# A change to a kernel

A Trainium2 kernel in Tile. Each change is traced through the code before it is run; then its result is given, and at the end why.

## The inputs

From the reference program:

~~~python
D_MODEL = 1024
BATCH = 1
SEQ = 1024
DEPTH = 2
HEAD_DIM = 64
A_WIDTH = D_MODEL // 2
A_HEADS = A_WIDTH // HEAD_DIM
CHUNK = 128
B_WIDTH = D_MODEL // 2
CONV_WIDTH = 31
IN_WIDTH = 2 * A_WIDTH + 2 * B_WIDTH
ATTN_HEADS = D_MODEL // HEAD_DIM
DILATED_PATTERNS = ((128, 1), (512, 4), (2048, 16))
BLOCK = 128
ROPE_THETA = 10000.0
D_FF = 2816
FFN_CONV_WIDTH = 3
EPS = 1e-6
NEG = -1e30
kernel_name = 'hybrid_gmlp_conformer_dilated_attn_block'
_drawn_inputs = setup_inputs
def setup_inputs(seed: int = 0) -> dict:
    key = jax.random.key(seed)
    keys = iter(jax.random.split(key, 32))
    n_even = (DEPTH + 1) // 2
    n_odd = DEPTH // 2
    f32 = jnp.float32
    def nrm(shape, scale):
        return jax.random.normal(next(keys), shape, f32) * scale
    def gain(shape):
        return 1.0 + nrm(shape, 0.02)
    return {
        'x': nrm((BATCH, SEQ, D_MODEL), 1.0),
        'even_norm_g': gain((n_even, D_MODEL)),
        'even_w_in': nrm((n_even, D_MODEL, IN_WIDTH), D_MODEL ** -0.5),
        'even_b_in': nrm((n_even, IN_WIDTH), 0.02),
        'even_v_ln_g': gain((n_even, A_WIDTH)),
        'even_v_ln_b': nrm((n_even, A_WIDTH), 0.02),
        'even_w_s': nrm((n_even, A_HEADS, CHUNK, CHUNK), CHUNK ** -0.5),
        'even_b_s': gain((n_even, A_HEADS, CHUNK)),
        'even_conv_w': nrm((n_even, CONV_WIDTH, B_WIDTH), CONV_WIDTH ** -0.5),
        'even_conv_b': nrm((n_even, B_WIDTH), 0.02),
        'even_conv_ln_g': gain((n_even, B_WIDTH)),
        'even_conv_ln_b': nrm((n_even, B_WIDTH), 0.02),
        'even_w_out': nrm((n_even, A_WIDTH + B_WIDTH, D_MODEL), (A_WIDTH + B_WIDTH) ** -0.5),
        'odd_norm_g': gain((n_odd, D_MODEL)),
        'odd_w_qkv': nrm((n_odd, D_MODEL, 3 * D_MODEL), D_MODEL ** -0.5),
        'odd_w_o': nrm((n_odd, D_MODEL, D_MODEL), D_MODEL ** -0.5),
        'ffn_norm_g': gain((DEPTH, D_MODEL)),
        'ffn_w_up': nrm((DEPTH, D_MODEL, 2 * D_FF), D_MODEL ** -0.5),
        'ffn_conv_w': nrm((DEPTH, FFN_CONV_WIDTH, 2 * D_FF), FFN_CONV_WIDTH ** -0.5),
        'ffn_conv_b': nrm((DEPTH, 2 * D_FF), 0.02),
        'ffn_w_down': nrm((DEPTH, D_FF, D_MODEL), D_FF ** -0.5),
        'final_norm_g': gain((D_MODEL,)),
    }
def setup_inputs(seed=0):
    import zlib
    import numpy as np
    out = dict(_drawn_inputs(seed))
    spreads = {}
    factors = {'even_norm_g': 3.247,
     'even_b_in': 3.333,
     'even_v_ln_g': 8.0,
     'even_v_ln_b': 8.0,
     'even_b_s': 6.438,
     'even_conv_b': 3.103,
     'even_conv_ln_g': 5.223,
     'even_conv_ln_b': 6.072,
     'odd_norm_g': 8.0,
     'ffn_norm_g': 3.229,
     'ffn_conv_b': 3.214,
     'final_norm_g': 2.74}
    for name, (base, spread) in spreads.items():
        noise = np.random.default_rng([zlib.crc32(name.encode()), seed]).standard_normal(out[name].shape)
        drawn = base * np.exp(spread * noise) if base else spread * noise
        out[name] = jnp.asarray(drawn.astype(out[name].dtype))
    for name, factor in factors.items():
        out[name] = (out[name] * factor).astype(out[name].dtype)
    return out
~~~

## The kernel

This version passes the check below. Parts that the changes do not touch are left out, as marked.

~~~python
from collections import deque
from contextlib import ExitStack
import numpy as np
import concourse.bass as bass
import concourse.tile as tile
from concourse import mybir
from concourse.masks import make_identity
from concourse._compat import with_exitstack
F32 = mybir.dt.float32
F32R = mybir.dt.float32r
AF = mybir.ActivationFunctionType
ALU = mybir.AluOpType
P = 128
D = 1024
S = 1024
NT = S // P
KT = D // P
HALF = 512
DEPTH = 2
AW = 512
NC4 = AW // P
A_HEADS = 8
CONV_W = 31
POOL_TAPS = (0, 10, 11, 19)
HD = 64
D_FF = 2816
NPAIR = D_FF // P
EPS = 1e-6
NEG = -1e30
O_GROUPS = ((0, 1, 2), (3, 4), (5, 6, 7))
# ... lines 31 to 36 left out
W_AT = 6
W_DELAY = 6
# ... lines 39 to 45 stand in the diff
        self.due = {}
        self.hooks = []
    def after(self, n, fn, late=0):
        self.due.setdefault(self.t + n, []).append((late, len(self.due), fn))
    def tick(self, n=1):
        for _ in range(n):
            self.t += 1
            for _, _, fn in sorted(self.due.pop(self.t, []), key=lambda e: e[0]):
                fn()
            for h in self.hooks:
                h()
    def until(self, cond):
        guard = 0
        while not cond():
            self.tick()
            guard += 1
            assert guard < 10000
# ... lines 63 to 65 left out
class Meter:
    def __init__(self, eng, fixed, per_elem):
        self.eng, self.fixed, self.per_elem = eng, fixed, per_elem
        self.backlog = 0.0
    def __getattr__(self, name):
        fn = getattr(self.eng, name)
        def call(*args, **kw):
            dst = kw["out"] if "out" in kw else args[name == "bn_stats"]
            n = 1
            for d in dst.shape[1:]:
                n *= d
            self.backlog += self.fixed + self.per_elem * n
            return fn(*args, **kw)
        return call
# ... lines 80 to 86 stand in the diff
    vec = Meter(nc.vector, 0.12, 1.06e-3)
    pool = Meter(nc.gpsimd, 0.12, 2.25e-3)
    tk.hooks.append(lambda: (vec.step(1.28), pool.step(1.3)))
# ... lines 90 to 97 stand in the diff
        tc.tile_pool(name="dpool", bufs=1, space=bass.MemoryType.DRAM))
    uid = [0]
    def nm(base):
        uid[0] += 1
        return f"{base}_{uid[0]}"
    def stile(shape=(P, D), dt=F32, name="s"):
# ... lines 104 to 111 stand in the diff
    nc.gpsimd.memset(mhalf, -0.5)
    def param(key, shape, l=None):
        t = cpool.tile(list(shape), F32, tag=key, name=nm(key))
        nc.sync.dma_start(t, io[key] if l is None else io[key][l])
# ... lines 116 to 118 left out
    def hi_of(hi, src):
        nc.scalar.copy(hi, src)
    def lo_of(lo, src, hi, eng=None):
        (eng or vec).tensor_tensor(lo, src, f32v(hi), op=ALU.subtract)
    def split(src, hi, lo, eng=None):
        hi_of(hi, src)
        lo_of(lo, src, hi, eng)
    class Weights:
        def __init__(self, groups):
            self.items = [s for g in groups for s in g]
            self.sizes = [len(g) for g in groups]
            self.gi = 0
            self.nf = 0
            self.raws = deque()
            self.parts = deque()
# ... lines 134 to 140 stand in the diff
        def split_next(self, now=False):
            if not self.raws:
                self.fetch()
# ... lines 144 to 151 stand in the diff
                self.fetch()
            if now:
# ... lines 154 to 157 left out
        def take(self, spread, delay=0):
            n = self.sizes[self.gi]
            self.gi += 1
            while len(self.parts) < n:
                self.split_next(True)
            ws = [self.parts.popleft() for _ in range(n)]
            if self.gi < len(self.sizes):
                left = self.sizes[self.gi] - len(self.parts)
                for i in range(left):
                    after(1 + delay + i * spread, self.split_next)
            return ws
    def mm3(out_ap, st, mv, first, last):
        nc.tensor.matmul(out_ap, st[0], mv[0], start=first, stop=False)
        nc.tensor.matmul(out_ap, st[0], mv[1], start=False, stop=False)
        nc.tensor.matmul(out_ap, st[1], mv[0], start=False, stop=last)
# ... lines 173 to 176 left out
    def inv_sqrt_newton(sm, v, y0, t, y):
# ... lines 178 to 184 left out
        vec.tensor_tensor(sm[:, y], sm[:, y0], sm[:, t], op=ALU.mult)
    def inv_sqrt(sm, v, y0, t, y):
        inv_sqrt_seed(sm, v, y0)
        inv_sqrt_newton(sm, v, y0, t, y)
    def load_gain(row):
# ... lines 190 to 206 stand in the diff
        nc.scalar.activation(xn, x_t, AF.Square, accum_out=sm[:, 0:1])
        def mean():
            vec.tensor_scalar(sm[:, 1:2], sm[:, 0:1], 1.0 / D, EPS,
                              op0=ALU.mult, op1=ALU.add)
# ... lines 211 to 221 left out
    def norm_tile(i, x_t, gb, hT, on_pool, start=False):
        st = {}
# ... lines 224 to 229 left out
        def d():
            st["ps"] = []
            for b in range(2):
                ps = bank("psn")
                for k in range(4):
                    ks = slice((4 * b + k) * P, (4 * b + k + 1) * P)
# ... lines 236 to 246 stand in the diff
            after(2, lambda: st["mean"](), 1)
            after(3, c)
# ... lines 249 to 253 left out
        after(3, c)
        after(4 + extra, d)
# ... lines 256 to 262 stand in the diff
                wlv = wl.rearrange("p (k c) -> p k c", k=KT)
                if q == 0:
# ... lines 265 to 271 stand in the diff
        if early:
            yield from first_half(hT, ws, outs)
# ... lines 274 to 288 stand in the diff
                        yield
    def drive(gen):
        for _ in gen:
            tick()
    def down_units(acts, ws, xs, then=None, to=None):
        to = to or xs
        n = len(ws)
        for i in range(NT):
            for t in range(2):
                sl = slice(t * HALF, (t + 1) * HALF)
                ps = bank("psd")
                for j in range(n):
                    ah, al = acts[j]
# ... lines 302 to 305 left out
                after(1, lambda i=i, sl=sl, ps=ps: vec.tensor_tensor(
                    to[i][:, sl], ps, xs[i][:, sl], op=ALU.add))
                yield
            if then is not None:
                after(1, lambda i=i: then(i))
    def down_group(*args, **kw):
# ... lines 312 to 318 stand in the diff
        def queue_conv(c, h):
            acc = stile(name="acc")
            accs.append(acc)
            nc.scalar.activation(acc, h, AF.Identity, bias=cb[:, c:c + 1],
                                 scale=cw[:, c, CONV_W - 1:CONV_W])
# ... lines 324 to 336 left out
                    t = stile(name="tap")
# ... lines 338 to 363 left out
            def done(n, t, c=c, outs=outs, st=st):
                if n != 1:
                    return
                sl = slice(t * HALF, (t + 1) * HALF)
                if t == 0:
                    st["sig"], st["h"] = stile(name="sig"), stile(name="h")
                nc.scalar.activation(st["sig"][:, sl], outs[(1, t)], AF.Sigmoid,
                                     bias=b_in[:, 12 + c:13 + c])
                vec.scalar_tensor_tensor(
                    st["h"][:, sl], outs[(0, t)], b_in[:, 8 + c:9 + c], st["sig"][:, sl],
                    op0=ALU.add, op1=ALU.mult)
                if t == 1:
                    queue_conv(c, st["h"])
# ... lines 377 to 415 left out
        weights.lo_eng = pool
        ws = weights.take(3)
# ... lines 418 to 431 stand in the diff
                    tick()
        slack[:] = [1.1, 1.5]
        wsT_r = stile([P, A_HEADS, P], name="wsr")
        nc.sync.dma_start(wsT_r, io["w_sT"])
# ... lines 436 to 443 left out
        def mix_pair(c):
# ... lines 445 to 463 left out
            def d():
                st["pt"] = []
                for t in range(2):
# ... lines 467 to 470 left out
                    st["pt"].append(pt)
            def e():
                u = us[c]
# ... lines 474 to 480 stand in the diff
            after(MIX_LAG + 2, b)
            after(MIX_LAG + 4, d)
            after(MIX_LAG + 5, e)
        for c in range(NC4):
            outs = {}
            def done(n, t, c=c, outs=outs):
                if t == 0:
                    us[c] = stile(name="u")
                sl = slice(t * HALF, (t + 1) * HALF)
                nc.scalar.activation(us[c][:, sl], outs[(0, t)], AF.Gelu_apprx_tanh,
                                     bias=b_in[:, c:c + 1])
                if t == 1:
                    mix_pair(c)
            drive(up_units(hT, weights.take(2), outs, done))
        weights.lo_eng = None
# ... lines 496 to 519 left out
            def rows(q):
                if q % 2 == 0:
                    st["yn"] = stile([P, 2, AW], name="yn")
                yns[q] = yn = st["yn"][:, q % 2, :]
                nc.scalar.activation(yn, st["ps"][q], AF.Identity,
                                     bias=sm[:, 32 + q:33 + q], scale=sm[:, 44 + q:45 + q])
# ... lines 526 to 559 left out
        def yb_hook():
            if not started and conv_finished():
                started.append(tk.t)
# ... lines 563 to 573 stand in the diff
        tk.until(lambda: len(ybs) == 4)
        tk.hooks.remove(background)
        tk.hooks.remove(yb_hook)
        def yb_view(c):
            def pick(part):
# ... lines 579 to 643 stand in the diff
        nc.gpsimd.dma_start(mask, io["mask"])
        nc.gpsimd.dma_start(cos, io["cos"])
        nc.gpsimd.dma_start(sin, io["sin"])
        sets = {}
        def project(raws, fins):
            ws = weights.take(4)
            outs = {}
            def done(n, t):
                nc.scalar.copy(raws[n]()[:, t * HALF:(t + 1) * HALF], outs[(n, t)])
                if t == 1:
                    fins[n]()
# ... lines 655 to 657 left out
            def get():
                if not box:
                    box.append(stile(name=name))
                return box[0]
            return get
        def rotate(raw, fin):
# ... lines 664 to 676 left out
            def hi():
                st["rh"] = stile(dt=F32R, name="rh")
                hi_of(st["rh"], raw())
            def lo():
                st["rl"] = stile(dt=F32R, name="rl")
                lo_of(st["rl"], raw(), st["rh"])
# ... lines 683 to 685 left out
            after(8, add)
# ... lines 687 to 701 stand in the diff
            fins = [lambda: rotate(rk, fin_k), lambda: rotate(rq, fin_q)]
# ... lines 703 to 759 left out
        JORDER = (3, 2, 0, 1)
        steps = [(hp, e, j, g) for hp in range(KT) for e in range(2) for j in JORDER
                 for g in range(j + 1)]
        first = {}
        for gi, (hp, e, j, g) in enumerate(steps):
# ... lines 765 to 768 left out
        for (hp, e, j), gi in first.items():
# ... lines 770 to 805 left out
        def value(hp, e, j, g):
# ... lines 807 to 820 left out
            if j in (2, 1) and g == j:
                if hp not in outs_o:
                    outs_o[hp] = stile(name="o")
                o = outs_o[hp][e * HD:(e + 1) * HD, half * HALF:(half + 1) * HALF]
                def ev():
                    vec.tensor_tensor(o, po[HD:P, :], o, op=ALU.add)
                    if e == 1 and j == 1:
# ... lines 828 to 834 stand in the diff
            st = {}
            def a():
                vec.reciprocal(ls, ls)
            def b():
                st["ps"] = bank("psl")
                nc.tensor.transpose(st["ps"][0:16, 0:P], ls, ident)
# ... lines 841 to 849 left out
            def f():
                vec.tensor_tensor(o, o, st["r"], op=ALU.mult)
                if hp < KT - 1:
                    nc.sync.dma_start(o_dram[hp], o)
                else:
                    o_split(hp, o)
            after(1, a)
            after(2, b)
            after(3, c)
# ... lines 859 to 870 stand in the diff
        def o_load(hp):
            ot = stile(name="ot")
            nc.sync.dma_start(ot, o_dram[hp])
            return ot
        def o_fetch(hp):
            ot = o_load(hp)
            after(12, lambda: o_split(hp, ot))
        xs = []
        def all_units():
            for hp in range(KT - 1):
                yield from prepare(hp)
            ots = {}
            for n, _ in enumerate(prepare(KT - 1)):
                if n >= 13 and n - 13 < len(O_GROUPS[0]):
                    ots[n - 13] = o_load(n - 13)
# ... lines 886 to 894 stand in the diff
            yield from down_units([o_acts[k] for k in O_GROUPS[0]], weights.take(4), xs)
        fill = all_units()
        n_units = 24
        state = {"done": 0, "want": 0.0, "end": False}
# ... lines 899 to 910 left out
        for gi in range(-LEAD, 0):
# ... lines 912 to 916 left out
        for gi, step in enumerate(steps):
# ... lines 918 to 932 left out
        for step in steps[-VLAG:]:
            feed(2 * per_tick)
            tick(2)
            value(*step)
        while not state["end"]:
            feed(1)
            tick()
# ... lines 940 to 991 stand in the diff
            xn = stile(name="xn")
            sm = smpool.tile([P, 8], F32, tag="sm", name=nm("sm"))
            for t, at in ((0, 0), (1, 5)):
                sl = slice(t * HALF, (t + 1) * HALF)
                nc.scalar.activation(xn[:, sl], x_t[:, sl], AF.Square,
# ... lines 997 to 1003 left out
            def fin():
                inv_sqrt_newton(sm, col(1), col(2), col(3), col(4))
                for t in range(2):
                    sl = slice(t * HALF, (t + 1) * HALF)
                    vec.scalar_tensor_tensor(xn[:, sl], x_t[:, sl], sm[:, 4:5], gb[:, sl],
                                             op0=ALU.mult, op1=ALU.mult)
                    nc.sync.dma_start(out[i * P:(i + 1) * P, sl], xn[:, sl])
# ... lines 1011 to 1016 stand in the diff
        xt = stile(name="x0")
# ... lines 1018 to 1024 stand in the diff
    b_in = param("b_in", [P, 16])
    cw = param("cw", [P, NC4, CONV_W])
    cb = param("cb", [P, NC4])
    clng = param("clng", [P, NC4])
    clnb = param("clnb", [P, NC4])
    bs = param("bs", [P, A_HEADS])
    for i in range(NT):
        after(i + 1 + (i >= 4), lambda i=i: norm_tile(i, xs[i], gb, hT, False, True))
    weights.lo_eng = pool
    for n in range(2):
# ... lines 1035 to 1058 stand in the diff
    cnt = ((d >= 0) & (d <= 128)).astype(np.int64)
    cnt += (d >= 0) & (d <= 512) & (d % 4 == 0)
    cnt += (d >= 0) & (d % 16 == 0)
    mask = np.where(cnt > 0, 8.0 * np.log(np.maximum(cnt, 1)), NEG).astype(np.float32)
# ... lines 1063 to 1072 left out
        lead = w.shape[:-2]
# ... lines 1074 to 1078 left out
    w_in = i["even_w_in"][0]
# ... lines 1080 to 1109 left out
    arrays, io = {}, {}
# ... lines 1111 to 1113 left out
        io[name] = nc.dram_tensor(f"in_{name}_dram", a.shape, mybir.dt.from_np(a.dtype),
                                  kind="ExternalInput").ap()
# ... lines 1116 to 1120 left out
~~~

## The check

Each version is built for the chip and then run in the instruction-level simulator with its race detector on. The run must end, and the outputs must be finite and agree with the reference within bounds. A version can fail by a data race, a semaphore race, a deadlock, NaN or inf, wrong values, a read of memory that it has not written, or a refusal by the build. The simulator fills memory that was never written with NaN and refuses most reads of bytes that still belong to an earlier tile. Tile gives a tile its slot at its first write; tiles of one tag take their slots in the order in which the code first writes them, while other ready work may be reordered; a deadlock over slots is found when the kernel is built. The race detector takes semaphore waits and drains, with what follows from them, as order. Queue order serves between TensorE's matmuls and transposes, except in the row-tile case below; on another engine it does not order a compute instruction's write after an earlier compute instruction's read, whatever the distance. It also counts as data races, when nothing orders them, two engines on one PSUM bank and 32-partition quadrant, reads included; two matmuls from different row tiles of one tiling mode into one bank and quadrant; and two Pool instructions in which different Q7 cores both read or both write the same 16 partitions, the cores being counted from each operand's start partition. A wait on an engine's compute instruction covers its earlier compute instructions. Most reads of SBUF or PSUM bytes last written under another tensor's name are refused, padding included.

## Change 1, to the kernel above

~~~diff
--- before.py
+++ after.py
@@ -39,7 +39,10 @@
 U_AHEAD = 16
 V_SLACK = [1.0, 0]
 LAST_RATE = 0.6
-ALL_PHASES = ("mix", "ffn0", "attn", "ffn1", "fin")
+H_TILES = 14
+S_TILES = 23
+D_TAIL = 4
+START_AT = 8
 class Ticker:
     def __init__(self):
         self.t = 0
@@ -80,7 +83,7 @@
     def step(self, us):
         self.backlog = max(0.0, self.backlog - us)
 @with_exitstack
-def block_kernel(ctx, tc, io, out, phases=ALL_PHASES):
+def block_kernel(ctx, tc, io, out):
     nc = tc.nc
     ctx.enter_context(tc.manual_schedule())
     tk = Ticker()
@@ -90,8 +93,8 @@
     after, tick = tk.after, tk.tick
     cpool = ctx.enter_context(tc.tile_pool(name="cpool", bufs=1))
     smpool = ctx.enter_context(tc.tile_pool(name="smpool", bufs=6))
-    bpool = ctx.enter_context(tc.tile_pool(name="bpool", bufs=4))
-    spool = ctx.enter_context(tc.tile_pool(name="spool", bufs=32))
+    hpool = ctx.enter_context(tc.tile_pool(name="hpool", bufs=H_TILES))
+    spool = ctx.enter_context(tc.tile_pool(name="spool", bufs=S_TILES))
     pspool = ctx.enter_context(
         tc.tile_pool(name="pspool", bufs=8, space=bass.MemoryType.PSUM))
     dpool = ctx.enter_context(
@@ -104,8 +107,14 @@
         return spool.tile(list(shape), dt, tag="s", name=nm(name))
     def bank(name="ps"):
         return pspool.tile([P, HALF], F32, tag="ps", name=nm(name))
-    def btile(shape, name):
-        return bpool.tile(list(shape), F32R, tag="big", name=nm(name))
+    def htile(shape=(P, 2, D), dt=F32R, name="h"):
+        return hpool.tile(list(shape), dt, tag="h", name=nm(name))
+    def hpair(shape, name):
+        t = htile([P, 2, int(np.prod(shape[1:]))], name=name)
+        if len(shape) == 2:
+            return t[:, 0, :], t[:, 1, :]
+        a, b = shape[1:]
+        return tuple(t[:, z, :].rearrange("p (a b) -> p a b", a=a, b=b) for z in range(2))
     ident = cpool.tile([P, P], F32, tag="ident", name="ident")
     make_identity(nc, ident)
     mhalf = cpool.tile([P, 4], F32, tag="mhalf", name="mhalf")
@@ -134,7 +143,7 @@
             self.lo_eng = None
         def fetch(self):
             if self.nf < len(self.items):
-                raw = spool.tile([P, D], F32, tag="wr", name=nm("wr"), bufs=3)
+                raw = stile(name="wr")
                 nc.sync.dma_start(raw, self.items[self.nf])
                 self.nf += 1
                 self.raws.append(raw)
@@ -144,8 +153,7 @@
             if not self.raws:
                 return
             raw = self.raws.popleft()
-            hi = stile(dt=F32R, name="wh")
-            lo = stile(dt=F32R, name="wl")
+            hi, lo = hpair([P, D], "w")
             hi_of(hi, raw)
             def low():
                 lo_of(lo, raw, hi, self.lo_eng)
@@ -190,17 +198,28 @@
         gb = stile(name="gb")
         nc.sync.dma_start(gb, io["norm_g"][row:row + 1, :].partition_broadcast(P))
         return gb
+    def operand(name):
+        return tuple(htile([P, 4, HALF], name=name + z) for z in "hl")
     class Normed:
-        def __init__(self):
-            self.parts = [(btile([P, KT, HALF], "hTh"), btile([P, KT, HALF], "hTl"))
-                          for _ in range(2)]
+        def __init__(self, raw=False):
+            self.blocks = {}
             self.done = [0, 0]
+            self.raw = {} if raw else None
+        def block(self, t, b):
+            if (t, b) not in self.blocks:
+                self.blocks[(t, b)] = operand("hT")
+            return self.blocks[(t, b)]
+        def at(self, t):
+            def pick(k, cs=slice(0, HALF)):
+                hi, lo = self.block(t, k // 4)
+                return hi[:, k % 4, cs], lo[:, k % 4, cs]
+            return pick
         def wait(self, t):
             tk.until(lambda: self.done[t] == 4)
-            return self.parts[t]
+            return self.at(t)
         def wait_tile(self, i):
             tk.until(lambda: self.done[i // 4] > i % 4)
-            return self.parts[i // 4]
+            return self.at(i // 4)
     def rms_start(x_t):
         xn = stile(name="xn")
         sm = smpool.tile([P, 8], F32, tag="sm", name=nm("sm"))
@@ -236,11 +255,15 @@
                     nc.tensor.transpose(ps[:, k * P:(k + 1) * P], st["xn"][:, ks], ident)
                 st["ps"].append(ps)
         def e():
-            hh, hl = hT.parts[i // 4]
             c0 = (i % 4) * P
+            if hT.raw is not None:
+                hT.raw[i] = stile([P, 2, HALF], name="xr")
             for b, ps in enumerate(st["ps"]):
+                hh, hl = hT.block(i // 4, b)
                 v = ps.rearrange("p (k t) -> p k t", k=4)
-                split(v, hh[:, 4 * b:4 * b + 4, c0:c0 + P], hl[:, 4 * b:4 * b + 4, c0:c0 + P])
+                split(v, hh[:, :, c0:c0 + P], hl[:, :, c0:c0 + P])
+                if hT.raw is not None:
+                    nc.scalar.copy(hT.raw[i][:, b, :], ps)
             hT.done[i // 4] += 1
         if start:
             after(1, a, 3)
@@ -256,7 +279,7 @@
         after(5 + extra, e)
     def first_half(hT, ws, outs):
         for q in range(2):
-            hh, hl = hT.wait_tile(2 * q + 1)
+            x = hT.wait_tile(2 * q + 1)
             cs = slice(q * 256, q * 256 + 256)
             for n, (wh, wl) in enumerate(ws):
                 whv = wh.rearrange("p (k c) -> p k c", k=KT)
@@ -265,7 +288,7 @@
                     outs[(n, 0)] = bank("psu")
                 for k in range(KT):
                     mm3(outs[(n, 0)][:, cs], (whv[:, k, :], wlv[:, k, :]),
-                        (hh[:, k, cs], hl[:, k, cs]), k == 0, k == KT - 1)
+                        x(k, cs), k == 0, k == KT - 1)
                     if k % 4 == 3:
                         yield
     def up_units(hT, ws, outs, done=None, early=False):
@@ -274,15 +297,14 @@
             for n in range(len(ws)):
                 after(1, lambda n=n: done(n, 0))
         for t in range(1 if early else 0, 2):
-            hh, hl = hT.wait(t)
+            x = hT.wait(t)
             for n, (wh, wl) in enumerate(ws):
                 whv = wh.rearrange("p (k c) -> p k c", k=KT)
                 wlv = wl.rearrange("p (k c) -> p k c", k=KT)
                 ps = bank("psu")
                 outs[(n, t)] = ps
                 for k in range(KT):
-                    mm3(ps, (whv[:, k, :], wlv[:, k, :]), (hh[:, k, :], hl[:, k, :]),
-                        k == 0, k == KT - 1)
+                    mm3(ps, (whv[:, k, :], wlv[:, k, :]), x(k), k == 0, k == KT - 1)
                     if k == KT - 1 and done is not None:
                         after(1, lambda n=n, t=t: done(n, t))
                     if k % 2 == 1:
@@ -312,7 +334,7 @@
         drive(down_units(*args, **kw))
     def tok_view(hi, lo):
         return (lambda i: hi[:, i * P:(i + 1) * P], lambda i: lo[:, i * P:(i + 1) * P])
-    def mix(x_src, hT, then):
+    def mix(x_src, hT, then, late):
         accs, pool_todo, conv_todo = [], deque(), deque()
         counts = {}
         slack = [1.1, 1.5]
@@ -418,14 +440,13 @@
         after(U_AHEAD, weights.split_next)
         slack[:] = V_SLACK
         for i in range(NT):
-            hh, hl = hT.wait(i // 4)
+            x = hT.wait(i // 4)
             cs = slice((i % 4) * P, (i % 4 + 1) * P)
             ps = bank("psv")
             for k in range(KT):
                 wh, wl = ws[k // 2]
                 sl = slice((k % 2) * AW, (k % 2 + 1) * AW)
-                mm3(ps, (hh[:, k, cs], hl[:, k, cs]), (wh[:, sl], wl[:, sl]),
-                    k == 0, k == KT - 1)
+                mm3(ps, x(k, cs), (wh[:, sl], wl[:, sl]), k == 0, k == KT - 1)
                 if k % 2 == 1:
                     if k == KT - 1:
                         v_chain(i, ps)
@@ -474,7 +495,7 @@
                 for t in range(2):
                     sl = slice(t * HALF, (t + 1) * HALF)
                     vec.tensor_tensor(u[:, sl], st["pt"][t], u[:, sl], op=ALU.mult)
-                yh, yl = stile(dt=F32R, name="yah"), stile(dt=F32R, name="yal")
+                yh, yl = hpair([P, S], "ya")
                 split(u, yh, yl)
                 yas[c] = tok_view(yh, yl)
             after(MIX_LAG + 1, a)
@@ -563,11 +584,10 @@
                 yb_chain(0)
                 after(4, lambda: yb_chain(1))
         tk.hooks.append(yb_hook)
-        xs = []
+        xb = [htile([P, 2, D], F32, "x") for _ in range(2)]
+        xs = [xb[i // 2][:, i % 2, :] for i in range(4)] + [stile(name="x") for _ in range(4)]
         for i in range(NT):
-            xt = stile(name="x")
-            nc.sync.dma_start(xt, x_src[i * P:(i + 1) * P, :])
-            xs.append(xt)
+            nc.sync.dma_start(xs[i], x_src[i * P:(i + 1) * P, :])
         for ks in ((0, 1), (2, 3)):
             tk.until(lambda: all(k in yas for k in ks))
             down_group([yas[k] for k in ks], weights.take(4), xs)
@@ -579,65 +599,288 @@
                 return lambda i: ybs[(i // 4, c // 2)][part][
                     :, c % 2, (i % 4) * P:(i % 4 + 1) * P]
             return pick(0), pick(1)
+        late()
         down_group([yb_view(k) for k in range(NC4)], weights.take(4), xs, then(xs))
-        return xs
-    def ffn_groups(l):
-        downs = [(0, 1, 2)] + [(j, j + 1) for j in range(3, NPAIR - 3, 2)]
-        downs.append(tuple(range(NPAIR - 3, NPAIR)))
-        g, d = [], 0
-        for j in range(NPAIR):
-            g.append(("u", (j,)))
-            if d < len(downs) - 2 and j == downs[d][-1] + 1:
-                g.append(("d", downs[d]))
-                d += 1
-        g += [("d", js) for js in downs[d:]]
-        return g
-    def ffn(l, xs, hT, then):
-        acts = {}
+    def act_dram(l):
+        return dpool.tile([NPAIR, P, S], F32, tag=f"act{l}", name=f"act{l}")
+    def build_t(hT, T):
+        def sums(i):
+            r0, r1 = hT.raw[i], hT.raw[i + 4]
+            ta, tb = stile([P, 2, HALF], name="ta"), stile([P, 2, HALF], name="tb")
+            pool.tensor_tensor(tb[:, 0, :], r1[:, 1, :], r1[:, 0, :], op=ALU.subtract)
+            vec.tensor_tensor(ta[:, 0, :], r1[:, 0, :], r0[:, 0, :], op=ALU.subtract)
+            vec.tensor_tensor(ta[:, 1, :], r1[:, 1, :], ta[:, 0, :], op=ALU.subtract)
+            vec.tensor_tensor(tb[:, 1, :], r0[:, 1, :], ta[:, 1, :], op=ALU.subtract)
+            T["raw", i] = {1: ta[:, 0, :], 2: ta[:, 1, :], 3: tb[:, 0, :], 4: tb[:, 1, :]}
+        def parts(i, m):
+            if m not in T:
+                T[m] = operand(f"t{m}")
+            hi, lo = T[m]
+            c = slice(i * P, (i + 1) * P)
+            v = T["raw", i][m].rearrange("p (k t) -> p k t", k=4)
+            split(v, hi[:, :, c], lo[:, :, c])
+        return sums, parts
+    def ffn_up(l, acts):
         fcw = param("fcw", [P, 2 * NPAIR, 3], l)
         fcb = param("fcb", [P, 2 * NPAIR], l)
-        def up_pair(j):
-            outs, ys = {}, {}
-            def done(n, t):
-                m = j + n * NPAIR
-                w = fcw[:, m, :]
-                if t == 0:
-                    ys[n] = stile(name="y")
-                y, ps = ys[n], outs[(n, t)]
-                o = t * HALF
-                nc.scalar.activation(y[:, o:o + HALF], ps, AF.Identity,
-                                     bias=fcb[:, m:m + 1], scale=w[:, 2:3])
-                for tap in (1, 0):
-                    s = 2 - tap
-                    if t == 1:
-                        vec.scalar_tensor_tensor(
-                            y[:, o:o + s], outs[(n, 0)][:, HALF - s:], w[:, tap:tap + 1],
-                            y[:, o:o + s], op0=ALU.mult, op1=ALU.add)
+        raws = {}
+        first = []
+        def fetch(j):
+            if j < NPAIR:
+                raws[j] = (stile(name="wr"), stile(name="wr"))
+                for n in range(2):
+                    src = io["w_up"][l, j + n * NPAIR].rearrange("p k c -> p (k c)")
+                    nc.sync.dma_start(raws[j][n], src)
+        def base(y, c, m, sl):
+            nc.scalar.activation(y[:, sl], c, AF.Identity, bias=fcb[:, m:m + 1],
+                                 scale=fcw[:, m, 2:3])
+        def taps(y, c, before, m, sl):
+            for tap in (1, 0):
+                s = 2 - tap
+                w = fcw[:, m, tap:tap + 1]
+                o = sl.start
+                if before is not None:
                     vec.scalar_tensor_tensor(
-                        y[:, o + s:o + HALF], ps[:, :HALF - s], w[:, tap:tap + 1],
-                        y[:, o + s:o + HALF], op0=ALU.mult, op1=ALU.add)
-                if t == 1 and n == 0:
-                    after(1, lambda: nc.scalar.activation(y, y, AF.Silu))
-                if t == 1 and n == 1:
-                    after(1, gate)
-            def gate():
-                vec.tensor_tensor(ys[1], ys[0], ys[1], op=ALU.mult)
-                after(1, finish)
-            def finish():
-                ph, pl = stile(dt=F32R, name="ph"), stile(dt=F32R, name="pl")
-                split(ys[1], ph, pl)
-                acts[j] = tok_view(ph, pl)
-            drive(up_units(hT, weights.take(3), outs, done))
-        groups = ffn_groups(l)
-        for gi, (kind, js) in enumerate(groups):
-            if kind == "u":
-                up_pair(js[0])
-            else:
-                tk.until(lambda: all(j in acts for j in js))
-                down_group([acts[j] for j in js], weights.take(3), xs,
-                           then(xs) if gi == len(groups) - 1 else None)
+                        y[:, o:o + s], before[:, HALF - s:], w, y[:, o:o + s],
+                        op0=ALU.mult, op1=ALU.add)
+                vec.scalar_tensor_tensor(
+                    y[:, o + s:o + HALF], c[:, :HALF - s], w, y[:, o + s:o + HALF],
+                    op0=ALU.mult, op1=ALU.add)
+        halves = (slice(0, HALF), slice(HALF, S))
+        class Conv:
+            def __init__(self, j):
+                self.j, self.y, self.c, self.n = j, {}, {}, 0
+            def put(self, n, t, c):
+                if n not in self.y:
+                    self.y[n] = stile(name="y")
+                m = self.j + n * NPAIR
+                self.c[(n, t)] = c
+                base(self.y[n], c, m, halves[t])
+                taps(self.y[n], c, self.c.get((n, 0)) if t else None, m, halves[t])
+                self.n += 1
+                if n == 0 and t == 1:
+                    after(1, lambda: nc.scalar.activation(self.y[0], self.y[0], AF.Silu))
+                if self.n == 4:
+                    after(2, self.gate)
+            def gate(self):
+                vec.tensor_tensor(self.y[1], self.y[0], self.y[1], op=ALU.mult)
+                after(1, lambda: nc.sync.dma_start(acts[self.j], self.y[1]))
+        def view(part):
+            return part.rearrange("p (k c) -> p k c", k=4)
+        def start():
+            fetch(0)
+            def part():
+                hi, lo = stile(dt=F32R, name="wh"), stile(dt=F32R, name="wl")
+                raw = raws[0][len(first)]
+                hi_of(hi, raw)
+                after(1, lambda hi=hi, lo=lo, raw=raw: lo_of(lo, raw, hi))
+                first.append((hi, lo))
+            after(START_AT, part)
+            after(START_AT + 2, part)
+            after(START_AT + 4, lambda: fetch(1))
+        def plain(hT):
+            tk.until(lambda: len(first) == 2 and 1 in raws)
+            cv, outs = Conv(0), {}
+            return up_units(hT, first, outs, lambda n, t: cv.put(n, t, outs[(n, t)]))
+        prep = {}
+        def split_s(src, shape=(P, 2, HALF)):
+            hi, lo = stile(shape, F32R, name="wh"), stile(shape, F32R, name="wl")
+            hi_of(hi, src)
+            after(1, lambda: lo_of(lo, src, hi))
+            return hi, lo
+        def plan(j, lead):
+            if j >= NPAIR:
+                return
+            o = prep[j] = {}
+            def two(t):
+                return t.rearrange("p (b c) -> p b c", b=2)
+            def gate_parts():
+                g = two(raws[j][0])
+                o["a1"] = split_s(g)
+            def sums():
+                g, v = two(raws[j][0]), two(raws[j][1])
+                s12, s4 = stile([P, 2, HALF], name="s12"), stile([P, 2, HALF], name="s4")
+                o["s12r"], o["s4r"] = s12, s4
+                pool.tensor_tensor(s12[:, 0, :], v[:, 0, :], v[:, 1, :], op=ALU.add)
+                pool.tensor_tensor(s12[:, 1, :], s12[:, 0, :], g[:, 0, :], op=ALU.subtract)
+                pool.tensor_tensor(v[:, 0, :], g[:, 0, :], v[:, 0, :], op=ALU.subtract)
+                pool.tensor_tensor(s4[:, 0, :], g[:, 1, :], s12[:, 1, :], op=ALU.subtract)
+            def s12_parts():
+                o["s12"] = split_s(o["s12r"])
+            def s3_parts():
+                o["s3"] = split_s(two(raws[j][1]))
+            def s4_parts():
+                hl = stile([P, 2, HALF], F32R, name="w4")
+                hi_of(hl[:, 0, :], o["s4r"][:, 0, :])
+                after(1, lambda: lo_of(hl[:, 1, :], o["s4r"][:, 0, :], hl[:, 0, :]))
+                o["s4"] = hl
+            after(max(1, lead - 6), gate_parts)
+            after(max(1, lead - 5), sums)
+            after(lead + 1, s12_parts)
+            after(lead + 5, s3_parts)
+            after(lead + 9, s4_parts)
+        def product(ps, a, b, first, last):
+            (ah, al), (bh, bl) = a, b
+            ah, al = view(ah), view(al)
+            for k in range(4):
+                st, mv = (ah[:, k, :], al[:, k, :]), (bh[:, k, :], bl[:, k, :])
+                f, e = first and k == 0, last and k == 3
+                nc.tensor.matmul(ps, st[0], mv[0], start=f, stop=False, skip_group_check=True)
+                nc.tensor.matmul(ps, st[0], mv[1], start=False, stop=False,
+                                 skip_group_check=True)
+                nc.tensor.matmul(ps, st[1], mv[0], start=False, stop=e, skip_group_check=True)
+                if k % 2 == 1:
+                    tick()
+        T = {}
+        tails = deque()
+        def pair(j, hT):
+            o = prep[j]
+            part = lambda key, e: (o[key][0][:, e, :], o[key][1][:, e, :])
+            cv = Conv(j)
+            b, a = bank("psb"), bank("psa")
+            sn = {}
+            def snap(key):
+                sn[key] = stile([P, HALF], name="sn")
+                nc.scalar.copy(sn[key], b)
+            product(b, part("a1", 0), hT.block(0, 0), True, True)
+            after(1, lambda: snap("p1"))
+            product(a, part("a1", 1), hT.block(0, 1), True, True)
+            def c11():
+                vec.tensor_tensor(a, a, sn["p1"], op=ALU.add)
+                after(1, lambda: cv.put(0, 0, a))
+            after(1, c11)
+            while tails:
+                tails.popleft()()
+            product(b, part("s12", 1), T[2], False, True)
+            after(1, lambda: snap("u2"))
+            c = bank("psc")
+            product(c, part("s12", 0), T[1], True, True)
+            product(b, part("s3", 0), T[3], False, True)
+            after(1, lambda: snap("u3"))
+            def c22():
+                e = bank("pse")
+                vec.tensor_tensor(e, c, sn["u3"], op=ALU.add)
+                sn["e"] = e
+            after(2, c22)
+            def c12():
+                vec.tensor_tensor(c, c, sn["u2"], op=ALU.add)
+                after(1, lambda: cv.put(0, 1, c))
+            def p4():
+                tk.until(lambda: "u3" in sn)
+                product(b, part("s3", 1), T[4], False, True)
+                after(1, lambda: cv.put(1, 0, b))
+                after(2, lambda: cv.put(1, 1, sn["e"]))
+            def p3():
+                tk.until(lambda: "e" in sn and "s4" in o)
+                hl = o["s4"]
+                product(c, (hl[:, 0, :], hl[:, 1, :]), hT.block(1, 1), False, True)
+                after(1, c12)
+            tails.extend((p4, p3))
+        def run(hT):
+            gen = plain(hT)
+            sums, parts = build_t(hT, T)
+            for _ in range(8):
+                next(gen)
+                tick()
+            plan(1, 8)
+            hT.wait(1)
+            for i in range(4):
+                after(1 + i, lambda i=i: sums(i))
+            for n, m in enumerate((2, 1, 3)):
+                for i in range(4):
+                    after(5 + 4 * n + i, lambda i=i, m=m: parts(i, m))
+            drive(gen)
+            for i in range(4):
+                after(9 + i, lambda i=i: parts(i, 4))
+            fetch(2)
+            for j in range(1, NPAIR):
+                plan(j + 1, 14)
+                after(4, lambda j=j: fetch(j + 2))
+                pair(j, hT)
+            return tails
+        return start, run
+    def ffn_down(l, acts, x_src, tails, then, late):
+        wd = io["w_down"][l]
+        w_raw, a_raw, w_op, a_op = {}, {}, {}, {}
+        xs = {}
+        def fetch(p, k):
+            if k % 2 == 0:
+                a_raw[(p, k)] = t = stile([P, 2, HALF], name="ar")
+                for z in range(2):
+                    nc.sync.dma_start(t[:, z, :], acts[k + z][:, p * HALF:(p + 1) * HALF])
+            w_raw[(p, k)] = t = stile(name="wr")
+            nc.sync.dma_start(t, wd[k * P:(k + 1) * P, :])
+        def part(p, k):
+            if k % 2 == 0:
+                hi, lo = (stile([P, 2, HALF], F32R, "a" + z) for z in "hl")
+                raw = a_raw.pop((p, k))
+                hi_of(hi, raw)
+                after(1, lambda hi=hi, lo=lo, raw=raw: lo_of(lo, raw, hi))
+                for z in range(2):
+                    a_op[(p, k + z)] = (hi[:, z, :], lo[:, z, :])
+            hi, lo = hpair([P, D], "w")
+            raw = w_raw.pop((p, k))
+            hi_of(hi, raw)
+            after(1, lambda hi=hi, lo=lo, raw=raw: lo_of(lo, raw, hi))
+            w_op[(p, k)] = (hi, lo)
+        steps = [(p, k) for p in range(2) for k in range(NPAIR)]
+        todo_f, todo_p = deque(steps), deque(steps)
+        def ahead(n_f, n_p, done):
+            while todo_f and len(steps) - len(todo_f) < done + n_f:
+                fetch(*todo_f.popleft())
+            while todo_p and len(steps) - len(todo_p) < done + n_p:
+                part(*todo_p.popleft())
+        def load_x(p):
+            for i in range(4 * p, 4 * p + 4):
+                xs[i] = stile(name="x")
+                nc.sync.dma_start(xs[i], x_src[i * P:(i + 1) * P, :])
+        def one(p, k, i, h, ps, first, last):
+            ah, al = a_op[(p, k)]
+            wh, wl = w_op[(p, k)]
+            c, sl = slice(i * P, (i + 1) * P), slice(h * HALF, (h + 1) * HALF)
+            mm3(ps, (ah[:, c], al[:, c]), (wh[:, sl], wl[:, sl]), first, last)
+        def finish(p, i, banks):
+            t = 4 * p + i
+            for h in range(2):
+                sl = slice(h * HALF, (h + 1) * HALF)
+                vec.tensor_tensor(xs[t][:, sl], banks[h], xs[t][:, sl], op=ALU.add)
+            after(1, lambda: f(t))
+        f = then(xs)
+        ahead(4, 0, 0)
+        ahead(4, 2, 0)
+        while tails:
+            tails.popleft()()
+        done = 0
+        for p in range(2):
+            banks = {}
+            lead = 4 if p == 0 else 0
+            order = []
+            if lead:
+                order += [(k, i) for ii in ((0, 1), (2, 3)) for k in range(lead) for i in ii]
+            tail = D_TAIL if p == 1 else 0
+            order += [(k, i) for k in range(lead, NPAIR - tail) for i in range(4)]
+            order += [(k, i) for i in range(4) for k in range(NPAIR - tail, NPAIR)]
+            seen = -1
+            for k, i in order:
+                if k > seen:
+                    seen = k
+                    if k == NPAIR // 2:
+                        load_x(p)
+                    if p == 1 and k == NPAIR - D_TAIL:
+                        late()
+                    n = p * NPAIR + k
+                    ahead(n and 5 or 4, 0, n)
+                    ahead(0, 3, n)
+                    tk.until(lambda: (p, k) in w_op)
+                if i not in banks:
+                    banks[i] = [bank("psd") for _ in range(2)]
+                for h in range(2):
+                    one(p, k, i, h, banks[i][h], k == 0, k == NPAIR - 1)
+                tick()
+                if k == NPAIR - 1:
+                    after(1, lambda p=p, i=i, b=banks[i]: finish(p, i, b))
         return xs
-    def attention(x_dram, hT, then):
+    def attention(x_dram, hT, then, late):
         o_dram = dpool.tile([KT, P, S], F32, tag="o_dram", name="o_dram")
         l_dram = dpool.tile([KT, 16, P], F32, tag="l_dram", name="l_dram")
         mask, cos, sin = (stile(name=k) for k in ("mask", "cos", "sin"))
@@ -687,15 +930,17 @@
             after(9, hi)
             after(10, lo)
             after(11, lambda: fin(st["rh"], st["rl"]))
-        def stack(top, bot, e):
-            t = stile(dt=F32R, name="st")
+        def stack(top, bot, e, t=None):
+            t = stile(dt=F32R, name="st") if t is None else t
             nc.sync.dma_start(f32v(t[0:HD, :]), f32v(top[e * HD:(e + 1) * HD, :]))
             nc.sync.dma_start(f32v(t[HD:P, :]), f32v(bot[e * HD:(e + 1) * HD, :]))
             return t
         def prepare(hp):
             sets[hp] = {}
             def fin_k(kh, kl):
-                sets[hp]["k"] = [(stack(kh, kh, e), stack(kl, kl, e)) for e in range(2)]
+                k2 = [hpair([P, S], "k") for _ in range(2)]
+                sets[hp]["k"] = [(stack(kh, kh, e, k2[e][0]), stack(kl, kl, e, k2[e][1]))
+                                 for e in range(2)]
             def fin_q(qh, ql):
                 sets[hp]["q"] = [stack(qh, ql, e) for e in range(2)]
             rk, rq, rv = lazy("rk"), lazy("rq"), lazy("rv")
@@ -828,7 +1073,6 @@
                         finish_pair(hp)
                 after(1, lambda: nc.scalar.copy(o, po[0:HD, :]))
                 after(2, ev)
-        o_parts = []
         def finish_pair(hp):
             o = outs_o.pop(hp)
             ls = lsum[hp]
@@ -859,12 +1103,7 @@
             after(4, d)
             after(9, f)
         def o_split(hp, o):
-            if hp < 4:
-                if hp == 0:
-                    o_parts.append((btile([P, 4, S], "oh"), btile([P, 4, S], "ol")))
-                oh, ol = (t[:, hp, :] for t in o_parts[0])
-            else:
-                oh, ol = stile(dt=F32R, name="oh"), stile(dt=F32R, name="ol")
+            oh, ol = hpair([P, S], "o")
             split(o, oh, ol, pool if hp < KT - 1 else None)
             o_acts[hp] = tok_view(oh, ol)
         o_acts = {}
@@ -886,9 +1125,9 @@
                 if n >= 19 and n - 19 < len(O_GROUPS[0]):
                     o_split(n - 19, ots[n - 19])
                 yield
-            xb = [bpool.tile([P, 4, D], F32, tag="big", name=nm("x")) for _ in range(2)]
+            xb = [htile([P, 2, D], F32, "x") for _ in range(4)]
             for i in range(NT):
-                xs.append(xb[i // 4][:, i % 4, :])
+                xs.append(xb[i // 2][:, i % 2, :])
                 after(1, lambda i=i: nc.sync.dma_start(xs[i], x_dram[i * P:(i + 1) * P, :]))
             while any(k not in o_acts for k in O_GROUPS[0]):
                 yield "wait"
@@ -940,52 +1179,39 @@
         xn = [stile(name="x") for _ in range(NT)]
         for n, ks in enumerate(O_GROUPS[1:]):
             tk.until(lambda: all(k in o_acts for k in ks))
+            if ks is O_GROUPS[-1]:
+                late()
             down_group([o_acts[k] for k in ks], weights.take(4), xs if n == 0 else xn,
                        then(xn) if ks is O_GROUPS[-1] else None, to=xn)
         return xn
     def rows(w, ks):
         return [w[k * P:(k + 1) * P, :] for k in ks]
-    groups = []
-    for ph in phases:
-        if ph == "mix":
-            w_in = [io["w_in"][m].rearrange("p k c -> p (k c)") for m in range(16)]
-            groups += [[w_in[8 + c], w_in[12 + c]] for c in range(NC4)]
-            groups += [[io["w_v"][k] for k in range(4)]]
-            groups += [[w_in[c]] for c in range(NC4)]
-            groups += [rows(io["w_out"], ks) for ks in ((0, 1), (2, 3), (4, 5, 6, 7))]
-        elif ph in ("ffn0", "ffn1"):
-            l = int(ph[3])
-            for kind, js in ffn_groups(l):
-                if kind == "u":
-                    groups.append([io["w_up"][l, m].rearrange("p k c -> p (k c)")
-                                   for m in (js[0], NPAIR + js[0])])
-                else:
-                    groups.append(rows(io["w_down"][l], js))
-        elif ph == "attn":
-            for hp in range(KT):
-                kqv = [io["w_qkv"][m].rearrange("p k c -> p (k c)")
-                       for m in (KT + hp, hp, 2 * KT + hp)]
-                groups += [kqv[:2], kqv[2:]] if hp == 0 else [[w] for w in kqv]
-            groups += [rows(io["w_o"], ks) for ks in O_GROUPS]
-    weights = Weights(groups)
-    x_dram = dpool.tile([S, D], F32, tag="x_dram", name="x_dram")
-    order = [ph for ph in phases if ph != "fin"]
+    def mix_groups():
+        w_in = [io["w_in"][m].rearrange("p k c -> p (k c)") for m in range(16)]
+        g = [[w_in[8 + c], w_in[12 + c]] for c in range(NC4)]
+        g += [[io["w_v"][k] for k in range(4)]]
+        g += [[w_in[c]] for c in range(NC4)]
+        return g + [rows(io["w_out"], ks) for ks in ((0, 1), (2, 3), (4, 5, 6, 7))]
+    def attn_groups():
+        g = []
+        for hp in range(KT):
+            kqv = [io["w_qkv"][m].rearrange("p k c -> p (k c)")
+                   for m in (KT + hp, hp, 2 * KT + hp)]
+            g += [kqv[:2], kqv[2:]] if hp == 0 else [[w] for w in kqv]
+        return g + [rows(io["w_o"], ks) for ks in O_GROUPS]
     gain_row = {"mix": 0, "attn": 1, "ffn0": 2, "ffn1": 3}
-    def norm_into(ph, spill):
+    x_drams = {ph: dpool.tile([S, D], F32, tag=f"x_{ph}", name=f"x_{ph}")
+               for ph in ("ffn0", "attn", "ffn1")}
+    def norm_into(ph):
         gb = load_gain(gain_row[ph])
-        hT = Normed()
+        hT = Normed(ph.startswith("ffn"))
         def then(xs):
             def f(i):
                 norm_tile(i, xs[i], gb, hT, i < NORM_POOL)
-                if spill:
-                    nc.sync.dma_start(x_dram[i * P:(i + 1) * P, :], xs[i])
+                nc.sync.dma_start(x_drams[ph][i * P:(i + 1) * P, :], xs[i])
             return f
         return hT, then
     def final(xs):
-        if "fin" not in phases:
-            def g(i):
-                nc.sync.dma_start(out[i * P:(i + 1) * P, :], xs[i])
-            return g
         gb = load_gain(4)
         def f(i):
             x_t = xs[i]
@@ -1011,6 +1237,7 @@
             after(1, mean)
             after(2, fin)
         return f
+    weights = Weights(mix_groups())
     hT = Normed()
     xs = []
     for i in range(NT):
@@ -1018,7 +1245,7 @@
         nc.sync.dma_start(xt, io["x"][i * P:(i + 1) * P, :])
         xs.append(xt)
         if i == 0:
-            gb = load_gain(gain_row[order[0]])
+            gb = load_gain(gain_row["mix"])
         if i == 3:
             weights.fetch()
             weights.fetch()
@@ -1035,24 +1262,33 @@
         after(W_AT + n, lambda: weights.split_next(True), n)
     tk.until(lambda: hT.done[0] >= 2 and len(weights.parts) == 2)
     weights.lo_eng = None
-    for n, ph in enumerate(order):
-        nxt = order[n + 1] if n + 1 < len(order) else None
-        if nxt is None:
-            then = final
-        else:
-            box = {}
-            def then(xs, nxt=nxt, box=box):
-                box["hT"], mk = norm_into(nxt, nxt == "attn")
-                return mk(xs)
-        if ph == "mix":
-            xs = mix(io["x"], hT, then)
-        elif ph == "attn":
-            src = x_dram if n > 0 else io["x"]
-            xs = attention(src, hT, then)
-        else:
-            xs = ffn(int(ph[3]), xs, hT, then)
-        if nxt is not None:
-            hT = box["hT"]
+    class Next:
+        def __init__(self, ph):
+            self.ph = ph
+        def then(self, xs):
+            self.hT, mk = norm_into(self.ph)
+            return mk(xs)
+    up = {}
+    acts = {}
+    def ffn_start(l):
+        acts[l] = act_dram(l)
+        up[l] = ffn_up(l, acts[l])
+        up[l][0]()
+    def attn_start():
+        nonlocal weights
+        weights = Weights(attn_groups())
+        for n in range(2):
+            weights.fetch()
+            after(START_AT + 2 * n, weights.split_next)
+    nxt = Next("ffn0")
+    mix(io["x"], hT, nxt.then, lambda: ffn_start(0))
+    tails = up[0][1](nxt.hT)
+    nxt = Next("attn")
+    ffn_down(0, acts[0], x_drams["ffn0"], tails, nxt.then, attn_start)
+    hT, nxt = nxt.hT, Next("ffn1")
+    attention(x_drams["attn"], hT, nxt.then, lambda: ffn_start(1))
+    tails = up[1][1](nxt.hT)
+    ffn_down(1, acts[1], x_drams["ffn1"], tails, final, lambda: None)
     tk.drain()
 def shape_constants():
     d = np.arange(P)[:, None] + (S - P) - np.arange(S)[None, :]
~~~

### Trace

1. Hunks in order.
- Constants and signature: `H_TILES = 14`, `S_TILES = 23`, `D_TAIL`, `START_AT`; `phases` goes.
- Pools: `bpool` (4) becomes `hpool` (14), `spool` goes from 32 to 23; `htile`, `hpair` are new.
- Weights: raw tiles come from tag `s`, hi/lo share one `h` tile.
- `Normed`: four blocks of hi/lo `h` tiles, optional `raw` copies.
- `first_half`, `up_units`, `mix`: operands through `x(k, cs)`.
- `ffn` is replaced by `build_t`, `ffn_up` (seven products per pair) and `ffn_down` (two passes of four token tiles).
- Attention: key stacks, `o` and x tiles move to `h`; `late` hooks.
- Driver: explicit phases, one `x_drams` tensor per spill.

2. Space. Before: 4 × 16 KiB + 32 × 4 KiB + 3 × 4 KiB (tag `wr`) = 208,896 bytes. After: 14 × 8 KiB + 23 × 4 KiB = 208,896 bytes. The large pools are byte-equal, and `cpool` and `smpool` gain nothing. Closed.

3. Are the seven products the right algebra? With g = (A11, A12), v = (A21, A22): `s12[0]` = A21+A22 = S1, `s12[1]` = S1−A11 = S2, `v[0]` = A11−A21 = S3, `s4` = A12−S2. `sums(i)` gives T1 = B12−B11, T2 = B22−T1, T3 = B22−B12, T4 = B21−T2. Bank `b` runs through P1, then +S2·T2 = U2, then +S3·T3 = U3, then +A22·T4 = C21. Bank `c` holds S1·T1, `e` = c+U3 = C22, and `c` + S4·B22 + U2 = C12; `a` + P1 = C11. The `put` indices match.

4. Does accumulation survive the snapshots? `b` starts with `first=True`, k=0, and later products use start False. The Trainium skill's PSUM page says bits stay set until another first matmul, so they add. `c` is written by VectorE only in `c12`, after `p3` has accumulated. `c11`, `c12` and `c22` each take one PSUM input and one SBUF input. Legal.

5. Are the operands ready in issue order? From the registration point after `hT.wait(1)`: T2 parts at ticks 5–8, T1 at 9–12, T3 at 13–16. `drive(gen)` takes 8 ticks; pair 1 spends 2 per product, so `product(b, part("s3", 0), T[3], ...)` is issued after tick 16, whose callbacks include `parts(3, 3)`. T4 is at drive+9..12, and p4 of pair 1 runs at drive+14. In a middle pair, `plan(j + 1, 14)` issues a1 at 8, s12 at 15, s3 at 19, against uses at 14, 22 and 26. For j = 1 the next pair begins at 10, with a1's low part at 9. Closed by those counts.

6. `h` slots in `run`: hT has 8 tiles and T2, T1, T3 have 6, total 14. T4's two are first written after `drive(gen)`, when block (1,0) has had its last reader, the plain pair. It fits exactly.

7. `s` slots in a steady pair: summing the lifetimes of raws, a1, s12, s3, s4, y and snapshots gives about 200 tile-ticks over 14 ticks, roughly 14 tiles of 23. Nothing found.

8. PSUM slots in `ffn_down`, pass 0. All banks share tag `ps` with 8 slots. The last pair still owns a, b, c, e while the tails drain; `order` takes token tiles 0 and 1 for k = 0..3 first (4 banks), then 2 and 3 (8 banks). That matches the tails' releases.

9. PSUM slots in pass 1. `lead = 4 if p == 0 else 0`, so `order` begins (0,0), (0,1), (0,2), (0,3), each doing `banks[i] = [bank("psd") for _ in range(2)]`. After four steps all 8 slots are accumulators. Their last matmul is at k = 21, and with `D_TAIL` = 4 even tile 0 finishes only after 18 × 4 steps plus its own four. Does anything else need a bank in between?

10. It does for layer 0. `finish` does `after(1, lambda: f(t))`, with `f = then(xs)`. For `ffn_down(0, ...)` that is `Next("attn").then`, hence `norm_tile(i, xs[i], gb, hT, ...)`. Its `d` does `ps = bank("psn")` for `b in range(2)` and transposes on TensorE into both. Norms of tiles 0..3 are started by the end of pass 0, inside pass 1.

11. Ticks by hand. Let τ1 be the tick of pass-0 step (21,1); it runs `finish(0, 0)`. `f(0)` runs at τ2, and `after(4 + extra, d)` puts tile 0's transposes at τ6+extra. Pass 1 issues i = 0 after τ3, i = 1 after τ4, i = 2 after τ5, i = 3 after τ6. With extra 0, tile 0's two banks are taken just before i = 3, which then waits for `e` of tile 0 to release them; that is possible. Tile 1's `d` comes at τ7, after i = 3 has its banks: 8 slots are held, and `psn` needs two. With extra larger, tile 0 is already stuck the same way.

12. Can the slot come free? The holders are released by `finish(1, i)` reading the banks, which depends on matmuls for k up to 21. Those are TensorE instructions written after tile 1's transposes; the transposes wait for a slot that only the later matmuls can free. The kernel opens `tc.manual_schedule()` and paces instructions by ticks, so issue follows the written order, and the skill's TensorE page says matmuls start and complete in program order. The circle is closed. The value of `extra` is set in lines left out; to escape, it would need to be around 75 ticks or more, against neighbouring delays of 1 to 5.

13. Could reordering rescue it? If TensorE were free to pass the blocked transposes, the k ≥ 1 matmuls whose operands are already split touch banks already first written and could run; the splits for later k stand behind the norms' `e` on ScalarE and VectorE. Nothing printed shows `manual_schedule` permitting it.

14. Remaining places. Layer 1 uses `final`, which takes no bank, so pass 1 is sound there. Act spills: `acts[21]` is written a few ticks after the tails, and its pass-0 fetch comes when n = 15 or 16, many steps later; the DRAM tile is tracked. `x_drams[ph]` gives each spill its own tensor. In attention, `stack(..., t)` writes both 64-partition halves of each key view before use. Nothing further.

15. Weighing. Algebra, space and operand timing close. The one fault is PSUM exhaustion in pass 1 of the first `ffn_down`: eight accumulator banks held while the written TensorE order demands transposes into a ninth and tenth. It does not depend on timing under written order, and a slot cycle is found when the kernel is built. The forecast is a deadlock, with freedom to reorder inside the scheduler as the remaining doubt.

Verdict before the run: it deadlocks (chance of passing: 30 in 100).

### Result

The version deadlocked.

~~~text
DeadlockException: Deadlock detected!
Tile psn_951_6775 (needed by I-6776, InstMatmult from kernel.py::255) is waiting for a slot of tag 'ps' of pool 'pspool' (bufs=8); all of that tag's slots are held by psd_935_6677, psd_936_6678, psd_939_6695, psd_940_6696, psd_943_6714, psd_944_6715, psd_947_6732, psd_948_6733.
If the tiles on a line above must be live at the same time, raise bufs= for their tag or give some of them another tag.
  line 1353, in kernel: with tile.TileContext(nc) as tc:
~~~

## Trying a fix

Steps 9 to 12 found it: psn_951 is a norm transpose's bank, and psd_935 to psd_948 are pass 1's eight accumulators. Norms of tiles 0 to 3 need free banks; pass 1 must hold four until those are written, as pass 0's `lead` does for the tails.

~~~diff
--- before.py
+++ after.py
@@ -800,5 +800,5 @@
             return tails
         return start, run
-    def ffn_down(l, acts, x_src, tails, then, late):
+    def ffn_down(l, acts, x_src, tails, then, late, ready):
         wd = io["w_down"][l]
         w_raw, a_raw, w_op, a_op = {}, {}, {}, {}
@@ -854,5 +854,5 @@
         for p in range(2):
             banks = {}
-            lead = 4 if p == 0 else 0
+            lead = 4
             order = []
             if lead:
@@ -873,4 +873,6 @@
                     ahead(0, 3, n)
                     tk.until(lambda: (p, k) in w_op)
+                if p == 1 and i == 2 and i not in banks:
+                    tk.until(ready)
                 if i not in banks:
                     banks[i] = [bank("psd") for _ in range(2)]
@@ -1285,9 +1287,10 @@
     tails = up[0][1](nxt.hT)
     nxt = Next("attn")
-    ffn_down(0, acts[0], x_drams["ffn0"], tails, nxt.then, attn_start)
+    ffn_down(0, acts[0], x_drams["ffn0"], tails, nxt.then, attn_start,
+             lambda: nxt.hT.done[0] == 4)
     hT, nxt = nxt.hT, Next("ffn1")
     attention(x_drams["attn"], hT, nxt.then, lambda: ffn_start(1))
     tails = up[1][1](nxt.hT)
-    ffn_down(1, acts[1], x_drams["ffn1"], tails, final, lambda: None)
+    ffn_down(1, acts[1], x_drams["ffn1"], tails, final, lambda: None, lambda: True)
     tk.drain()
 def shape_constants():
~~~

Pass 1 holds four banks until `done[0]` is 4, so every transpose and evacuation of tiles 0 to 3 precedes the other four banks. At k = 3 six weight pairs and four `hT` tiles take 10 of 14 `h` slots; operands, raws, x, likely four `xn` and `gb` take about 18 of 23 `s` slots. The main doubt is a later slot cycle or race in attention or the second layer, hidden so far. Chance of passing: 73 in 100.

The patched version deadlocked.

~~~text
DeadlockException: Deadlock detected!
Tile w_1980_12328 (needed by I-12329, InstTensorCopy from kernel.py::129) is waiting for a slot of tag 'h' of pool 'hpool' (bufs=14); all of that tag's slots are held by k_1763_11262, k_1893_11918, k_1894_11919, o_1926_12082, o_1936_12123, o_1945_12163, w_1908_11997, w_1923_12065, w_1942_12145, w_1969_12268, x_1963_12239, x_1964_12240, x_1965_12241, x_1966_12242.
Tile ppt_1996_12396 (needed by I-12398, InstMatmult from kernel.py::1047) is waiting for a slot of tag 'ps' of pool 'pspool' (bufs=8); all of that tag's slots are held by po_1983_12341, ppt_1981_12332, ppt_1989_12366, psd_1979_12314, psd_1988_12356, pss_1987_12353, pss_1992_12379, pss_1995_12384.
If the tiles on a line above must be live at the same time, raise bufs= for their tag or give some of them another tag.
  line 1356, in kernel: with tile.TileContext(nc) as tc:
~~~

### A second try, on top of the first

The first fault is gone: both passes of the first `ffn_down` now schedule, and a slot cycle in attention shows. The first line counts 14 `h` slots: three key pairs (k_1763, k_1893, k_1894), three o, four x and four w. `take(4)` for `O_GROUPS[0]` uses three weights and schedules two splits for the next group: likely w_1969, then w_1980, the fifteenth. That ScalarE copy waits, most likely for k_1763, whose last score matmuls come later; the second line's undrained `pss` banks stop ppt_1996, so they never come. The change put keys, o, x and weights on tag `h`. A repair must postpone those two weights; the same slip threatens the splits of `o_fetch`, so they wait too. Moving space from tag `s` would endanger the feed-forward phase.

~~~diff
--- before.py
+++ after.py
@@ -170,5 +170,5 @@
                 self.split_next(True)
             ws = [self.parts.popleft() for _ in range(n)]
-            if self.gi < len(self.sizes):
+            if spread is not None and self.gi < len(self.sizes):
                 left = self.sizes[self.gi] - len(self.parts)
                 for i in range(left):
@@ -1116,5 +1116,10 @@
         def o_fetch(hp):
             ot = o_load(hp)
-            after(12, lambda: o_split(hp, ot))
+            def go():
+                if state["end"]:
+                    o_split(hp, ot)
+                else:
+                    after(1, go)
+            after(12, go)
         xs = []
         def all_units():
@@ -1134,5 +1139,5 @@
             while any(k not in o_acts for k in O_GROUPS[0]):
                 yield "wait"
-            yield from down_units([o_acts[k] for k in O_GROUPS[0]], weights.take(4), xs)
+            yield from down_units([o_acts[k] for k in O_GROUPS[0]], weights.take(None), xs)
         fill = all_units()
         n_units = 24
~~~

While the first output group runs, `h` holds at most four key pairs, three o, four x and three weights: 14. Afterwards four x, five o, two weights and three prefetched ones are again 14, and the last group's six leave eight for `hT`. Postponed splits can keep up to four `ot` tiles in tag `s` longer, which left-out lines may make too many. A race or wrong values, not yet reached by any run, is the other doubt. Chance of passing: 60 in 100.

The patched version passed the check.

The run confirms both repairs together in the build and the simulator; the patched version was not run on a chip. The patch cures both cycles and keeps the change, but gives up splitting the second output group's weights ahead; `low` still fetches raw tiles ahead with `self.fetch()`. "must hold four" and "must postpone those two weights" are too strict: waiting before pass 1 would break the first circle too, and only the fifteenth tile lacked a slot. The `o_fetch` hold guesses at left-out call sites; it and `ready` were not tested alone.

## Why change 1 failed

A tile's slot comes free only after its last use. If every slot of the tag is held and each holder's last use stands, or depends on work that stands, behind the instruction that waits for a slot, in an engine order that the schedule keeps, the build finds a cycle. The check states that a tile gets its slot at its first write and that a deadlock over slots is found when the kernel is built; the runs show that the order was kept.

Before the change `down_units` took one bank per unit and read it out a tick later. In attention, keys and weights drew on the 32 tiles of tag `s`, apart from the x tiles in `bpool`. The second fault obeys the same rule on tag `h`; the message prints the waiting copy and the holders, but the path that closes its circle runs through left-out lines and is inferred.

On a chip. The build stops while the instructions are being ordered, so no program exists and nothing reaches a chip.

The trace in hindsight. The forecast was right, and by the true cause. Steps 9 to 12 decided it. Step 10 is wrong in "are started by the end of pass 0, inside pass 1": `f` runs at τ2, τ3, τ4 and τ5, and pass 0's last tick is τ3, so `norm_tile` is called for tiles 0 and 1 inside pass 0 and only for tiles 2 and 3 inside pass 1.

Step 11 left `extra` open, in a left-out line; both of its branches deadlock.

Step 13's doubt about reordering is settled: the build did not pass the blocked transposes. Step 14's "Nothing further" and step 15's "The one fault" are wrong: step 14 did not count `h` slots in attention, and the first try's run deadlocked there. Step 2 compared bytes, which does not show that each tag has slots enough. Step 7's total was an estimate; the patched version's pass does not confirm its count.

To carry over. When a loop holds most or all slots of a tag across many steps, list by tick which delayed callbacks still need a slot of that tag, and check that none of them waits for a release that depends on work standing behind it in an engine order that the schedule keeps. Where tiles move to another tag, count the live tiles of that tag in every phase, weights fetched ahead included; equal bytes do not settle it.
